# A change to a kernel

A Trainium2 kernel in Tile. Each change is traced through the code before it is run; then its result is given, and at the end why.

## The inputs

From the reference program:

~~~python
D_MODEL = 2048
BATCH = 1
SEQ = 512
DEPTH = 2
DEC_BATCH = 1
DEC_SEQ = 64
PAST_LEN = 128
CHUNK = 64
N_EVEN = (DEPTH + 1) // 2
N_ODD = DEPTH // 2
A_HEADS = 8
A_HEAD_DIM = 128
A_WIDTH = A_HEADS * A_HEAD_DIM
IDX_HEADS = 16
IDX_DIM = 64
IDX_W_SCALE = (IDX_HEADS * IDX_DIM) ** -0.5
TOPK_MAX = 256
A_QBLOCK = 32
N_BUCKETS = 32
MAX_DISTANCE = 128
B_HEAD_DIM = 64
B_WIDTH = D_MODEL
B_HEADS = B_WIDTH // B_HEAD_DIM
B_GROUPS = 4
B_HPG = B_HEADS // B_GROUPS
B_STATE = 128
CONV_W = 4
B_CONV_DIM = B_WIDTH + 2 * B_GROUPS * B_STATE
DT_MIN = 1e-3
DT_MAX = 1e-1
C_HEADS = 16
Q_LORA = 512
KV_LORA = 512
QK_NOPE = 128
QK_ROPE = 64
V_DIM = 128
C_WIDTH = C_HEADS * V_DIM
ROPE_THETA = 10000.0
MLA_SCALE = (QK_NOPE + QK_ROPE) ** -0.5
C_QBLOCK = 128
ALPHA = (2 * DEPTH) ** 0.25
BETA = (8 * DEPTH) ** -0.25
EPS = 1e-5
SPLIT0 = (A_WIDTH, A_WIDTH, A_WIDTH, A_WIDTH, IDX_HEADS * IDX_DIM, IDX_DIM, IDX_HEADS, B_WIDTH, B_CONV_DIM, B_HEADS)
W_IN0 = sum(SPLIT0)
~~~

The reference program's inputs, by name, type and shape:

~~~text
x_prompt: float32 [1, 512, 2048]
x_sample: float32 [1, 64, 2048]
cache_a_k: float32 [1, 1, 128, 8, 128]
cache_a_v: float32 [1, 1, 128, 8, 128]
cache_a_kidx: float32 [1, 1, 128, 64]
state_b_conv: float32 [1, 1, 3, 3072]
state_b_ssm: float32 [1, 1, 32, 64, 128]
cache_c_latent: float32 [1, 1, 128, 512]
cache_c_krope: float32 [1, 1, 128, 64]
t5_bias: float32 [32, 8]
w_in0: float32 [1, 2048, 10352]
w_out0: float32 [1, 3072, 2048]
conv_w: float32 [1, 4, 3072]
conv_b: float32 [1, 3072]
dt_bias: float32 [1, 32]
a_log: float32 [1, 32]
d_skip: float32 [1, 32]
ssm_norm_w: float32 [1, 2048]
ln0_g: float32 [1, 2048]
ln0_b: float32 [1, 2048]
w_in1: float32 [1, 2048, 3136]
q_norm_w: float32 [1, 512]
kv_norm_w: float32 [1, 512]
w_uq: float32 [1, 512, 3072]
w_ukv: float32 [1, 512, 4096]
w_out1: float32 [1, 2048, 2048]
ln1_g: float32 [1, 2048]
ln1_b: float32 [1, 2048]
~~~

## The kernel

This version passes the check below. Parts that the changes do not touch are left out, as marked.

~~~python
import math
from contextlib import ExitStack
import numpy as np
import concourse.bass as bass
import concourse.tile as tile
from concourse import mybir
from concourse._compat import with_exitstack
import concourse._compat as _compat
def _warn_once_fixed(msg, *args, **kwargs):
    kwargs.pop("level", None)
    pass
_compat.warn_once_per_call_stack = _warn_once_fixed
_compat.log.warn_once_per_call_stack = _warn_once_fixed
try:
    import concourse.bass as _b
    _b.log.warn_once_per_call_stack = _warn_once_fixed
except Exception:
    pass
F32 = mybir.dt.float32
F32R = mybir.dt.float32r
I32 = mybir.dt.int32
AF = mybir.ActivationFunctionType
OP = mybir.AluOpType
AX = mybir.AxisListType
PSUM = bass.MemoryType.PSUM
DRAM = bass.MemoryType.DRAM
T = 576
TP = 512
TS = 64
HALF = 288
PAST = 128
NEG = -1e30
SENT = -3.0e38
INVIS = -2.5e38
ALPHA = (2 * 2) ** 0.25
EPS = 1e-5
A_SCALE = 128 ** -0.5
C_SCALE = 192 ** -0.5
IW_SCALE = (16 * 64) ** -0.5
G_ID, G_VIS, G_ONE = 0, 128, 256
G_LN = 384
G_QN = G_LN + 64
G_KVN = G_QN + 4
G_NORM = G_KVN + 4
G_D = G_NORM + 16
GC = G_D + 16
L_TRI, L_CEN, L_UP = 0, 128, 256
L_CW = 384
L_CB = L_CW + 96
L_ST = L_CB + 24
L_DTB = L_ST + 72
L_AL = L_DTB + 32
LC = L_AL + 32
def dram_ap(t, off, ap):
    return bass.AP(tensor=t.tensor, offset=t.offset + off, ap=ap)
@with_exitstack
def tile_step(ctx, tc, io, units, n_units):
    nc = tc.nc
    V, A, PL, PE, SP = nc.vector, nc.scalar, nc.gpsimd, nc.tensor, nc.sync
    gp = ctx.enter_context(tc.tile_pool(name="gp", bufs=1))
    wp = ctx.enter_context(tc.tile_pool(name="wp", bufs=4))
    xp = ctx.enter_context(tc.tile_pool(name="xp", bufs=1))
    sm = ctx.enter_context(tc.tile_pool(name="sm", bufs=4))
    pp = ctx.enter_context(tc.tile_pool(name="pp", bufs=2, space=PSUM))
    dp = ctx.enter_context(tc.tile_pool(name="dp", bufs=1, space=DRAM))
    mixs = dp.tile([24, 128, T], F32, name="mixs")
    ys = dp.tile([16, 128, T], F32, name="ys")
    gts = dp.tile([16, 128, T], F32, name="gts")
    gsc = dp.tile([8, 128, 640], F32, name="gsc")
    rows = dp.tile([2, 32, T], F32, name="rows")
    krs = dp.tile([64, T], F32, name="krs")
    qrs = dp.tile([8, 128, T], F32, name="qrs")
    wts = {}
    def w_load(u):
        if u >= n_units or ("raw", u) in wts:
            return
        off, n = units[u]
        raw = wp.tile([128, 1024], F32, name="wraw", tag="wraw", bufs=2)
        SP.dma_start(raw[:, :n], dram_ap(io["wall"], off, [[n, 128], [1, n]]))
        wts["raw", u] = raw
    def w_split(u):
        if u >= n_units or ("hi", u) in wts:
            return
        w_load(u)
        n = units[u][1]
        raw = wts["raw", u]
        hi = wp.tile([128, 1024], F32R, name="whi", tag="whi")
        lo = wp.tile([128, 1024], F32R, name="wlo", tag="wlo")
        A.copy(hi[:, :n], raw[:, :n])
        V.tensor_sub(lo[:, :n], raw[:, :n], hi[:, :n].bitcast(F32))
        wts["hi", u], wts["lo", u] = hi, lo
        wts["raw", u] = None
    def w_part(u, q, load):
        if ("raw", u) not in wts:
            wts["raw", u] = wp.tile([128, 1024], F32, name="wraw", tag="wraw", bufs=2)
            wts["hi", u] = wp.tile([128, 1024], F32R, name="whi", tag="whi")
            wts["lo", u] = wp.tile([128, 1024], F32R, name="wlo", tag="wlo")
        c = slice(256 * q, 256 * q + 256)
        raw, hi, lo = (wts[a, u] for a in ("raw", "hi", "lo"))
        if load:
            SP.dma_start(raw[:, c], dram_ap(io["wall"], units[u][0] + 256 * q, [[1024, 128], [1, 256]]))
        else:
            A.copy(hi[:, c], raw[:, c])
            V.tensor_sub(lo[:, c], raw[:, c], hi[:, c].bitcast(F32))
    def w_get(u):
        w_split(u)
        w_split(u + 1)
        return wts["hi", u], wts["lo", u]
    def w_ahead(u):
        w_split(u + 2)
        w_load(u + 3)
        w_load(u + 4)
    bg = []
    width = [2]
    def spawn(g):
        bg.append(g)
        return g
    def tick(n=1):
        for _ in range(n):
            for g in list(bg[:width[0]]):
                try:
                    next(g)
                except StopIteration:
                    bg.remove(g)
    def drain():
        while bg:
            tick()
    ucur = [0]
    def take():
        ucur[0] += 1
        return ucur[0] - 1
    def mm3(out, hi, lo, xh, xl, start, stop):
        for a, b, s in ((hi, xh, 0), (hi, xl, 1), (lo, xh, 2)):
            for hf in range(2):
                PE.matmul(out(hf), a, b(hf), start=start and s == 0, stop=stop and s == 2)
    def psd():
        return pp.tile([128, 2, 512], F32, name="pd", tag="d")
    def pss():
        return pp.tile([128, 512], F32, name="ps", tag="s")
    def pst():
        return pp.tile([128, 512], F32, name="pt", tag="t")
    def dense_block(mv, nk, post, m=128):
        ps = psd()
        for u8 in range(nk // 8):
            u = take()
            hi, lo = w_get(u)
            for q in range(2):
                for kk in range(4 * q, 4 * q + 4):
                    k = u8 * 8 + kk
                    xh, xl = mv(k)
                    mm3(lambda hf: ps[:m, hf, :HALF], hi[:, kk * 128:kk * 128 + m], lo[:, kk * 128:kk * 128 + m],
                        lambda hf: xh[:, hf * HALF:(hf + 1) * HALF], lambda hf: xl[:, hf * HALF:(hf + 1) * HALF],
                        k == 0, k == nk - 1)
                if q == 0:
                    w_ahead(u)
                else:
                    wts["hi", u] = wts["lo", u] = None
                if not (q == 1 and u8 == nk // 8 - 1):
                    tick()
        post(ps)
        tick()
    def dense_pair(mv, nk, posts, pre=None):
        pss_ = [psd(), psd()]
        for u8 in range(nk // 8):
            us = [take(), take()]
            ww = []
            for u in us:
                w_split(u)
                ww.append((wts["hi", u], wts["lo", u]))
            w_load(us[1] + 1)
            for kk in range(8):
                k = u8 * 8 + kk
                if pre is not None:
                    pre(k)
                xh, xl = mv(k)
                for ps, (hi, lo) in zip(pss_, ww):
                    mm3(lambda hf: ps[:, hf, :HALF], hi[:, kk * 128:kk * 128 + 128], lo[:, kk * 128:kk * 128 + 128],
                        lambda hf: xh[:, hf * HALF:(hf + 1) * HALF], lambda hf: xl[:, hf * HALF:(hf + 1) * HALF],
                        k == 0, k == nk - 1)
                if kk == 0:
                    w_split(us[1] + 1)
                    w_load(us[1] + 2)
                if kk % 2 == 1 and k < nk - 1:
                    tick()
            for u in us:
                wts["hi", u] = wts["lo", u] = None
        for ps, post in zip(pss_, posts):
            post(ps)
            tick()
    def dense_halves(mv, nk, nb, post, pre=None):
        us = [[0] * (nk // 8) for _ in range(nb)]
        for u8 in range(nk // 8):
            for b in range(nb):
                u = take()
                w_split(u)
                us[b][u8] = u
        pb = [psd() for _ in range(nb)]
        for hf in range(2):
            c = slice(hf * HALF, hf * HALF + HALF)
            for k in range(nk):
                if pre is not None:
                    pre(k, hf)
                x_h, x_l = mv(k)
                w = slice(128 * (k % 8), 128 * (k % 8) + 128)
                for b in range(nb):
                    hi, lo = wts["hi", us[b][k // 8]], wts["lo", us[b][k // 8]]
                    for i, (a, x) in enumerate(((hi, x_h), (hi, x_l), (lo, x_h))):
                        PE.matmul(pb[b][:, hf, :HALF], a[:, w], x[:, c], start=(k == 0 and i == 0),
                                  stop=(k == nk - 1 and i == 2))
                if k % 4 == 3:
                    tick()
            for b in range(nb):
                post(b, hf, pb[b][:, hf, :HALF])
        for b in range(nb):
            for u in us[b]:
                wts["hi", u] = wts["lo", u] = None
    def ev(ps):
        return ps[:, :, :HALF]
    def two(ap):
        return ap.rearrange("p (h n) -> p h n", h=2)
    cg = gp.tile([128, GC], F32, name="cg")
    ident = cg[:, G_ID:G_ID + 128]
    onecol = cg[:, G_ONE:G_ONE + 1]
    def stat_rows(srcs, count, ln, c0, n, outs):
        tiles = [(c, min(128, c0 + n - c)) for c in range(c0, c0 + n, 128)]
        w = len(tiles)
        p = pst()
        for j, s in enumerate(srcs):
            for i, (c, m) in enumerate(tiles):
                PE.matmul(p[:m, j * 8 + i:j * 8 + i + 1], s[:, c:c + m], onecol, start=True, stop=True)
        st = sm.tile([128, 6, 8], F32, name="st", tag="st", bufs=2)
        V.memset(st, 1.0)
        ns = len(srcs)
        last = tiles[-1][1]
        for q1, i0, i1 in ((128, 0, w - 1), (last, w - 1, w)):
            V.tensor_scalar(st[:q1, 0:ns, i0:i1], p[:q1, 0:16].rearrange("p (a b) -> p a b", b=8)[:, :ns, i0:i1],
                            1.0 / count, None, op0=OP.mult)
        x, r, t = st[:, 5, 0:w], st[:, 3, 0:w], st[:, 4, 0:w]
        mean, nm = st[:, 0, 0:w], st[:, 2, 0:w]
        if ln:
            V.tensor_mul(nm, mean, mean)
            V.scalar_tensor_tensor(x, st[:, 1, 0:w], EPS, nm, op0=OP.add, op1=OP.subtract)
            V.tensor_scalar(nm, mean, -1.0, None, op0=OP.mult)
        else:
            V.tensor_scalar(x, mean, EPS, None, op0=OP.add)
        V.tensor_scalar(t.bitcast(I32), x.bitcast(I32), 1, None, op0=OP.logical_shift_right)
        V.tensor_scalar(r.bitcast(I32), t.bitcast(I32), -1, 0x5f3759df, op0=OP.mult, op1=OP.add)
        for _ in range(3):
            V.scalar_tensor_tensor(t, r, -0.5, r, op0=OP.mult, op1=OP.mult)
            V.tensor_mul(t, t, x)
            V.scalar_tensor_tensor(r, t, 1.5, r, op0=OP.add, op1=OP.mult)
        yield
        for v, o in zip((r, nm), outs):
            p1 = pss()
            p2 = pst() if n > 512 else None
            for i, (c, m) in enumerate(tiles):
                d = p1[:, c - c0:c - c0 + m] if i < 4 else p2[:, :m]
                PE.matmul(d, v[:m, i:i + 1].to_broadcast([m, 128]), ident[:m, :m], start=True, stop=True)
            k = min(n, 512)
            A.copy(o[:, c0:c0 + k], p1[:, :k])
            if n > 512:
                V.tensor_copy(o[:, c0 + 512:c0 + n], p2[:, :n - 512])
        yield
    def softmax_parts(big, npt, qk, vn, vs, out, ready=lambda: True):
        S, PT = {}, {}
        for step in range(7):
# ... lines 267 to 269 left out
            if 0 <= j < 5:
                s = S.pop(j)
                p = pst()
                pt = big.tile([128, 512], F32, name="pt", tag="pt", bufs=npt)
# ... lines 274 to 297 left out
    def normalise(s, n, rows_, nm, scale=1.0, src=None):
        sums = sm.tile([128, 2], F32, name="sums", tag="sums")
        A.activation(s[:rows_, :n], (s if src is None else src)[:rows_, :n], AF.Exp, bias=nm[:rows_], scale=scale,
                     accum_out=sums[:rows_, 0:1])
        V.reciprocal(sums[:rows_, 1:2], sums[:rows_, 0:1])
        V.tensor_scalar(s[:rows_, :n], s[:rows_, :n], sums[:rows_, 1:2], None, op0=OP.mult)
    fpool = [tc.alloc_tile_pool(name="fp", bufs=20)]
    lp = tc.alloc_tile_pool(name="lp", bufs=1, side="right")
    def f():
        return fpool[0].tile([128, 584], F32, name="f", tag="f")
    xh = [xp.tile([128, T], F32R, name=f"xh{k}") for k in range(16)]
    xl = [xp.tile([128, T], F32R, name=f"xl{k}") for k in range(16)]
    cl = lp.tile([128, LC], F32, name="cl")
    xraw = {}
    def x_load(k):
        if k < 16:
            xraw[k] = f()
            SP.dma_start(xraw[k][:, :T], io["xT"][k])
    def x_split(k):
        r = xraw.pop(k)
        A.copy(xh[k], r[:, :T])
        V.tensor_sub(xl[k], r[:, :T], xh[k].bitcast(F32))
# ... lines 320 to 327 left out
    fo = io["o"]
    W = {}
# ... lines 330 to 334 left out
    dtn = lp.tile([128, 5, 32], F32, name="dtn")
    ncn = lp.tile([128, 5, 32], F32, name="ncn")
    etl = lp.tile([128, 5, 32], F32, name="etl")
    ela = lp.tile([128, 5, 32], F32, name="ela")
    def post_b0(ps):
# ... lines 340 to 348 left out
        for src, n in ((ikp, 512), (iks, 192)):
            h = lp.tile([128, 512], F32R, name="ikh", tag="xdt", bufs=5)
            l = lp.tile([128, 512], F32R, name="ikl", tag="xdt", bufs=5)
# ... lines 352 to 356 left out
    def small_proj(b):
# ... lines 358 to 376 left out
        A.activation(z, z, AF.Exp, scale=-1.0)
        V.tensor_scalar(w, z, 2.0, None, op0=OP.add)
# ... lines 379 to 384 left out
        V.scalar_tensor_tensor(q, q, 1.0, z, op0=OP.add, op1=OP.mult)
        V.tensor_scalar(w, dtx, 0.0, None, op0=OP.max)
        V.scalar_tensor_tensor(dtn, q, 2.0, w, op0=OP.mult, op1=OP.add)
# ... lines 388 to 394 left out
        for a, (m, dst) in enumerate(((cen, ncn), (up, etl), (one, ela))):
            PE.matmul(p[:, a * 160:a * 160 + 128], m, adt[:, 0:4, :], start=True, stop=True)
            mm = 128 if a == 2 else 64
            PE.matmul(p[:mm, a * 160 + 128:a * 160 + 160], m[:64, :mm], adt[:64, 4, :], start=True, stop=True)
        for a, dst in enumerate((ncn, etl, ela)):
            for rr, c0, c1 in ((128, 0, 4), (128 if a == 2 else 64, 4, 5)):
                A.activation(dst[:rr, c0:c1],
                             p[:rr, a * 160:(a + 1) * 160].rearrange("p (i c) -> p i c", c=32)[:, c0:c1],
                             AF.Copy if a == 0 else AF.Exp, scale=-1.0 if a == 0 else 1.0)
        yield
        for a, m in enumerate((cen, tri)):
            p, p2 = pss(), pst()
            for i in range(4):
                PE.matmul(p[:32, i * 128:(i + 1) * 128], adt[:, i, :], m, start=True, stop=True)
            PE.matmul(p2[:32, 0:64], adt[:64, 4, :], m[:64, :64], start=True, stop=True)
            r = f()
            fn = AF.Copy if a == 0 else AF.Exp
# ... lines 412 to 415 left out
    def idx_pair(j, iq):
        for par in range(2):
            h = 2 * j + par
            pr = slice(64 * par, 64 * par + 64)
            for i in (1, 2, 3):
                n = 128 * (i + 1)
                p = pss()
                qs = slice(i * 128, (i + 1) * 128)
                PE.matmul(p[:, :n], iq[par][:, qs], ikh[0][:, 0:n], start=True, stop=False)
                PE.matmul(p[:, :n], iq[par][pr, qs], ikl[0][pr, 0:n], start=False, stop=True)
                parts = [(p[:, :n], W[i][:, :n], iwn[:, i, h:h + 1])]
                if i == 1:
                    PE.matmul(p[:64, 256:448], iq[par][:, 512:576], ikh[1][:, 0:192], start=True, stop=False)
                    PE.matmul(p[:64, 256:448], iq[par][pr, 512:576], ikl[1][pr, 0:192], start=False, stop=True)
                    parts.append((p[:64, 256:448], W[1][:64, 256:448], iwn[:64, 4, h:h + 1]))
                r = f()
                for src, dst, w in parts:
# ... lines 433 to 438 left out
                yield
        idx_done.append(j)
    idx_done = []
    def topk():
# ... lines 443 to 447 left out
        for s, n in jobs:
            pr = s.shape[0]
            for r in range(n):
                m8 = sm.tile([128, 8], F32, name="m8", tag="m8", bufs=2)
# ... lines 452 to 456 left out
            yield
        topk_done.append(1)
    topk_done = []
    def t5_prep():
# ... lines 461 to 465 left out
        for h in range(8):
            p, p2 = pss(), pst()
            col = e2[:32, 128 + h:129 + h].to_broadcast([32, 128])
            PE.matmul(p, col, e1[:32, 0:512], start=True, stop=True)
            PE.matmul(p2[:, 0:128], col, e2[:32, 0:128], start=True, stop=True)
            r, r2 = f(), f()
            V.tensor_copy(r[:, 0:512], p)
# ... lines 473 to 475 left out
            yield
    mvx = lambda k: (xh[k], xl[k])
    iqs = {}
    def post_iq(j):
        def post(ps):
# ... lines 481 to 483 left out
            X_ = []
            for par in range(2):
                x = lp.tile([128, T], F32R, name="iqx", tag="RG"[par], bufs=2)
                a, b = (slice(0, 64), slice(64, 128))[::1 if par == 0 else -1]
                pv = ps[a, :, :HALF]
                A.copy(two(x[a]), pv)
                V.tensor_sub(two(x[b]), pv, two(x[a].bitcast(F32)))
                X_.append(x)
            spawn(idx_pair(j, X_))
            if j == 7:
                spawn(topk())
        return post
    def pre_x(k):
        if k < 8 and k % 2 == 0:
            for u in range(2):
                w_part(u, k // 2, False)
        x_split(k)
        x_load(k + 8)
    dense_pair(mvx, 16, [post_b0, post_iq(0)], pre=pre_x)
    spawn(t5_prep())
    width[0] = 2
    for j in range(1, 8):
        dense_block(mvx, 16, post_iq(j))
        tick()
    bco = lp.tile([128, 24, 2, 3], F32, name="bco")
    X = {}
    def post_conv(cb, key):
        def post(ps):
            raw = f()
            PL.memset(raw[:, 0:3], 0.0)
            PL.tensor_scalar(raw[:, 515:518], cl[:, L_ST + 3 * cb:L_ST + 3 * cb + 3], 1.0, None, op0=OP.mult)
            A.copy(raw[:, 3:291], ps[:, 0, 0:288])
            A.copy(raw[:, 291:515], ps[:, 1, 0:224])
            A.copy(raw[:, 518:582], ps[:, 1, 224:288])
            PL.tensor_scalar(bco[:, cb, 0, :], raw[:, 512:515], 1.0, None, op0=OP.mult)
            PL.tensor_scalar(bco[:, cb, 1, :], raw[:, 579:582], 1.0, None, op0=OP.mult)
            acc = f()
            a = acc[:, :579]
# ... lines 522 to 530 left out
    cw2 = lp.tile([128, 120], F32, name="cw2")
    V.tensor_scalar(cw2, cl[:, L_CW:L_CW + 120], 0.5, None, op0=OP.mult)
    cw, cbias = cw2[:, 0:96], cw2[:, 96:120]
    def silu_from(ps, dst=None):
        zh, th = f(), f()
        A.activation(two(zh[:, :T]), ev(ps), AF.Copy, scale=0.5)
        A.activation(th[:, :T], zh[:, :T], AF.Tanh)
        V.scalar_tensor_tensor(zh[:, :T], th[:, :T], 1.0, zh[:, :T], op0=OP.add, op1=OP.mult)
        return zh
    def post_z(key):
        def post(ps):
            X[key] = silu_from(ps)
        return post
    def hslot():
        return lp.tile([128, 512], F32, name="hst", tag="hst", bufs=5)
    def ssd(g):
        B_, C_ = X.pop(("B", g)), X.pop(("C", g))
        col = lambda i: slice(128 * i, 128 * i + 128) if i < 4 else slice(515, 579)
        hs0 = hslot()
        SP.dma_start(hs0, io["ssm"][:, 512 * g:512 * g + 512])
        cbm = lp.tile([128, 576], F32, name="cbm", tag="cbm", bufs=1)
        tri = cl[:, L_TRI:L_TRI + 128]
        p, p2 = pss(), pst()
        for i in range(4):
            PE.matmul(p[:, i * 128:(i + 1) * 128], B_[:, col(i)], C_[:, col(i)], start=True, stop=True)
        PE.matmul(p2[:64, 0:64], B_[:, col(4)], C_[:, col(4)], start=True, stop=True)
        V.tensor_mul(cbm[:, 0:512].rearrange("p (i n) -> p i n", n=128), p.rearrange("p (i n) -> p i n", n=128),
                     tri[:, None, :].to_broadcast([128, 4, 128]))
        V.tensor_mul(cbm[:64, 512:576], p2[:64, 0:64], tri[:64, :64])
        yield
        bn = lp.tile([128, 640], F32, name="bn", tag="bn", bufs=1)
# ... lines 562 to 567 left out
        yield
        hsl = slice(8 * g, 8 * g + 8)
        v8 = lambda ap: ap.rearrange("p (h d) -> p h d", d=64)
        xdt = []
        for i in range(5):
# ... lines 573 to 576 left out
            xd = lp.tile([128, 512], F32, name="xdt", tag="xdt", bufs=5)
            V.tensor_mul(v8(xd[:m]), v8(p[:m]), dtn[:m, i, hsl].unsqueeze(2).to_broadcast([m, 8, 64]))
            xdt.append(xd)
            yield
        hst = {4: hs0}
        for i in (4, 0, 1, 2, 3):
            m = 128 if i < 4 else 64
            x2 = lp.tile([128, 512], F32, name="tmp", tag="tmp", bufs=2)
            PL.tensor_mul(v8(x2[:m]), v8(xdt[i][:m]), etl[:m, i, hsl].unsqueeze(2).to_broadcast([m, 8, 64]))
            yield
            p = pss()
            PE.matmul(p, bn[:m, i * 128:(i + 1) * 128], x2[:m], start=True, stop=True)
            hn = hslot()
            if i == 0:
                A.copy(hn, p)
            else:
                h0 = hst[4] if i == 4 else hst[i]
                PL.tensor_mul(v8(hn), v8(h0), ela[:, i, hsl].unsqueeze(2).to_broadcast([128, 8, 64]))
                V.tensor_add(hn, hn, p)
            if i in (3, 4):
                SP.dma_start(fo["ssm"][0 if i == 3 else 1, :, 512 * g:512 * g + 512], hn)
            else:
                hst[i + 1] = hn
# ... lines 600 to 602 left out
        for j in range(4):
            G_ = []
            ea = lp.tile([128, T], F32, name="ea", tag="ea", bufs=1)
# ... lines 606 to 608 left out
            for par in range(2):
                h = 8 * g + 2 * j + par
                R = lp.tile([128, T], F32, name="R", tag="R", bufs=2)
                SP.dma_start(R, dram_ap(rows[0], h * T, [[0, 128], [1, T]]))
                G = lp.tile([128, T], F32, name="G", tag="G", bufs=2)
                for i in range(5):
                    m = 128 if i < 4 else 64
                    cs = slice(128 * i, 128 * i + m)
                    V.tensor_scalar(G[:m, cs], R[:m, cs], ncn[:m, i, h:h + 1], 0.0, op0=OP.add, op1=OP.min)
                A.activation(G[:, 0:512], G[:, 0:512], AF.Exp)
                A.activation(G[:64, 512:576], G[:64, 512:576], AF.Exp)
                V.tensor_mul(G[:, 0:512], G[:, 0:512], cbm[:, 0:512])
                V.tensor_mul(G[:64, 512:576], G[:64, 512:576], cbm[:64, 512:576])
                G_.append(G)
            xt = X.pop(("x", g, j))
            xd = lp.tile([128, T], F32, name="tmp", tag="tmp", bufs=2)
            dcol = cg[:, G_D + 4 * g + j:G_D + 4 * g + j + 1]
            PL.tensor_scalar(xd[:, 0:512], xt[:, 0:512], dcol, None, op0=OP.mult)
            PL.tensor_scalar(xd[:, 512:576], xt[:, 515:579], dcol, None, op0=OP.mult)
            yield
            pa, pi = pss(), pst()
            for i in range(4):
                for par in range(2):
                    PE.matmul(pa[64 * par:64 * par + 64, 128 * i:128 * i + 128],
                              xdt[i][:, 128 * j + 64 * par:128 * j + 64 * par + 64],
                              G_[par][:, 128 * i:128 * i + 128], start=True, stop=True)
            for par in range(2):
                PE.matmul(pi[64 * par:64 * par + 64, 448:512],
                          xdt[4][:64, 128 * j + 64 * par:128 * j + 64 * par + 64],
                          G_[par][:64, 512:576], start=True, stop=True)
            for i in range(1, 5):
                m = 128 if i < 4 else 64
                PE.matmul(pi[:, 128 * (i - 1):128 * (i - 1) + m], hst[i][:, 128 * j:128 * j + 128], C_[:, col(i)],
                          start=True, stop=True)
            y = f()
            V.tensor_add(y[:, 0:512], pa, xd[:, 0:512])
            V.tensor_add(y[:, 512:576], pi[:, 448:512], xd[:, 512:576])
            t1 = lp.tile([128, 448], F32, name="tmp", tag="tmp", bufs=2)
            V.tensor_mul(t1, pi[:, 0:448], ea[:, 128:576])
            PL.tensor_add(y[:, 128:576], y[:, 128:576], t1)
            while ("z", g, j) not in X:
                yield
            zt = X.pop(("z", g, j))
            PL.tensor_mul(y[:, :T], y[:, :T], zt[:, :T])
            if sqs is None:
                sqs = f()
                A.activation(sqs[:, :T], y[:, :T], AF.Square)
            else:
                sq = f()
                A.activation(sq[:, :T], y[:, :T], AF.Square)
                PL.tensor_add(sqs[:, :T], sqs[:, :T], sq[:, :T])
            ys_[j] = y
            yield
        rb = f()
        rg = stat_rows([sqs], 512, False, 0, T, [rb])
        next(rg)
        yield
        next(rg)
        for j in range(4):
            y = ys_[j]
            nw = cg[:, G_NORM + 4 * g + j:G_NORM + 4 * g + j + 1]
            V.scalar_tensor_tensor(y[:, :T], y[:, :T], nw, rb[:, :T], op0=OP.mult, op1=OP.mult)
            SP.dma_start(mixs[4 * g + j], y[:, :T])
        yield
    width[0] = 2
    for g in range(4):
        dense_block(mvx, 16, post_conv(16 + g, ("B", g)))
        dense_block(mvx, 16, post_conv(20 + g, ("C", g)))
        for j in range(4):
            dense_block(mvx, 16, post_conv(4 * g + j, ("x", g, j)))
        if g == 3:
            SP.dma_start(fo["bconv"], bco)
        spawn(ssd(g))
        for j in range(4):
            dense_block(mvx, 16, post_z(("z", g, j)))
    ATT = {}
    def post_a(kind, h):
        def post(ps):
            if kind == "g":
                ATT["g", h] = silu_from(ps)
                return
            t = f()
            A.copy(two(t[:, :T]), ev(ps))
            ATT[kind, h] = t
            if kind == "k":
                SP.dma_start(fo["ak"][h], t[:, :T])
            if kind == "v":
                SP.dma_start(fo["av"][h], t[:, :T])
        return post
    def attn_a(h, ap_):
        assert topk_done
        q, k, v = (ATT.pop((c, h)) for c in "qkv")
        ck = ap_.tile([128, 128], F32, name="ck", tag="ck", bufs=2)
        cv = ap_.tile([128, 128], F32, name="cv", tag="cv", bufs=2)
# ... lines 703 to 706 left out
        BM = [f(), f(), f()]
        PL.tensor_add(BM[2][:, 0:512], Th[:, 0:512], W[3][:, 0:512])
        PL.tensor_add(BM[1][:, 0:384], Th[:, 128:512], W[2][:, 0:384])
        PL.tensor_add(BM[0][:, 0:256], Th[:, 256:512], W[1][:, 0:256])
        PL.tensor_add(BM[0][:64, 256:448], Th[:64, 256:448], W[1][:64, 256:448])
        PL.tensor_add(BM[1][:, 384:512], Th[:, 384:512], cg[:, G_VIS:G_VIS + 128])
        bias = {0: BM[1][:, 384:512], 1: BM[0][:, 0:256], 2: BM[1][:, 0:384], 3: BM[2][:, 0:512], 4: BM[0][:64, 256:448]}
        p, p2 = pss(), pst()
        for i in range(4):
# ... lines 716 to 719 left out
        vs = ap_.tile([64, 128], F32, name="vs", tag="vs", bufs=2)
        A.copy(vs, p2[:64, 0:128])
        yield
        def qk(i):
            p = pss()
            if i < 4:
                n, r = 128 * (i + 1), 128
                PE.matmul(p[:, :n], q[:, i * 128:(i + 1) * 128], k[:, 0:n], start=True, stop=True)
            else:
                n, r = 192, 64
                PE.matmul(p[:64, 0:128], q[:, 512:576], ck, start=True, stop=True)
                PE.matmul(p[:64, 128:192], q[:, 512:576], k[:, 512:576], start=True, stop=True)
            s = f()
            V.scalar_tensor_tensor(s[:r, :n], p[:r, :n], A_SCALE, bias[i], op0=OP.mult, op1=OP.add)
            nm = sm.tile([128, 1], F32, name="nm", tag="nm")
            V.tensor_reduce(nm[:r], s[:r, :n], axis=AX.X, op=OP.max, negate=True)
            normalise(s, n, r, nm)
            return s
        def out(j, o):
            g = ATT["g", h]
            c = slice(128 * j, 128 * j + 128) if j < 4 else slice(512, 576)
            V.tensor_mul(g[:, c], o, g[:, c])
            if j == 4:
                ATT.pop(("g", h))
                SP.dma_start(mixs[16 + h], g[:, :T])
        for _ in softmax_parts(ap_, 4, qk, lambda kt: vn[:, kt * 128:(kt + 1) * 128],
# ... lines 746 to 752 left out
    for kind, h in order:
        dense_block(mvx, 16, post_a(kind, h))
        if kind == "v":
            if ap_ is None:
                drain()
                lp.release()
                ap_ = tc.alloc_tile_pool(name="apool", bufs=1, side="right", reuse_waits="tile")
            spawn(attn_a(h, ap_))
    ar = []
    arp = []
    mraw = {}
    def m_load(k):
        if k < 24 and k not in mraw:
            mraw[k] = f()
            SP.dma_start(mraw[k][:, :T], mixs[k])
    def pre_m(k):
        if k == 16:
            drain()
            for i in W:
                W[i] = None
            ap_.release()
            arp.append(tc.alloc_tile_pool(name="arp", bufs=1, side="right", reuse_waits="tile"))
            ar.extend(arp[0].tile([128, T if a < 8 else 704], F32R, name=f"ar{a}") for a in range(16))
        m_load(k)
        if k != 15:
            m_load(k + 1)
        r = mraw.pop(k)
        h, l = mvm(k)
        A.copy(h[:, :T], r[:, :T])
        V.tensor_sub(l[:, :T], r[:, :T], h[:, :T].bitcast(F32))
    def mvm(k):
        return (xh[k], xl[k]) if k < 16 else (ar[k - 16][:, :T], ar[k - 8][:, :T])
    Y, XR = {}, {}
    S12 = []
    def res_load(o, src):
        if o < 16 and o not in XR:
            XR[o] = f()
            SP.dma_start(XR[o][:, :T], src[o])
            if src is ys:
                c = G_LN + 16 + o
                A.activation(XR[o][:, :T], XR[o][:, :T], AF.Identity, bias=cg[:, c:c + 1])
    def post_out(o, src):
        def post(ps, c=slice(0, T), eng=PL):
            if o not in Y:
                res_load(o, src)
                Y[o] = f()
            x, y = XR[o], Y[o]
            n = c.stop - c.start
            v = two if n == T else (lambda ap: ap)
            V.scalar_tensor_tensor(v(y[:, c]), v(x[:, c]), ALPHA, ev(ps) if n == T else ps, op0=OP.mult, op1=OP.add)
            if not S12:
                S12.extend([f(), f()])
                A.copy(S12[0][:, :T], y[:, :T])
                A.activation(S12[1][:, :T], y[:, :T], AF.Square)
            else:
                A.activation(x[:, c], y[:, c], AF.Square)
                eng.tensor_add(S12[0][:, c], S12[0][:, c], y[:, c])
                eng.tensor_add(S12[1][:, c], S12[1][:, c], x[:, c])
            if c.stop == T:
                XR[o] = None
            if 1 < o + 1 < 16:
                res_load(o + 1, src)
        return post
    def ln_stats(hf):
        if not LNR:
            LNR.extend([f(), f()])
        g = stat_rows(S12, 2048, True, hf * HALF, HALF, LNR)
        next(g)
        next(g)
    def ln_tile(o, hf, lc, eng):
        y = Y[o][:, hf * HALF:hf * HALF + HALF]
        rb, nm = (r[:, hf * HALF:hf * HALF + HALF] for r in LNR)
        eng.tensor_add(y, y, nm)
        c = G_LN + 32 * lc + o
        V.scalar_tensor_tensor(y, y, cg[:, c:c + 1], rb, op0=OP.mult, op1=OP.mult)
        return y, cg[:, c + 16:c + 17]
    def out_last(o0):
        posts = {}
        def post(b, hf, ps):
            o = o0 + b
            if o not in posts:
                posts[o] = post_out(o, o_src[0])
            posts[o](ps, slice(hf * HALF, hf * HALF + HALF), V)
            if o == 15:
                ln_stats(hf)
        return post
    LNR = []
    o_src = [io["xT"]]
    dense_pair(mvm, 24, [post_out(0, io["xT"]), post_out(1, io["xT"])], pre=pre_m)
    for o in range(2, 15):
        dense_block(mvm, 24, post_out(o, io["xT"]))
    dense_halves(mvm, 24, 1, out_last(15))
    S12.clear()
    ready = [0]
    def ln0_tile(o, hf):
        t, b = ln_tile(o, hf, 0, V if o % 4 == 3 else PL)
        c = slice(hf * HALF, hf * HALF + HALF)
        A.activation(xh[o][:, c], t, AF.Identity, bias=b)
        V.scalar_tensor_tensor(xl[o][:, c], t, b, xh[o][:, c].bitcast(F32), op0=OP.add, op1=OP.subtract)
        if hf == 1:
            SP.dma_start(ys[o], Y[o][:, :T])
    def pre_y(k, hf):
        while ready[0] < 16 * hf + min(16, k + 3):
            ln0_tile(ready[0] % 16, ready[0] // 16)
            ready[0] += 1
    CQ = {}
    def post_c(kind, j):
        def post(ps):
            t = f()
            A.copy(two(t[:, :T]), ev(ps))
            CQ[kind, j] = t
            if j == 3:
                spawn(c_norm(kind))
        return post
    def c_norm(kind):
        ts_ = [CQ.pop((kind, j)) for j in range(4)]
        s = f()
        A.activation(s[:, :T], ts_[0][:, :T], AF.Square)
        for j in range(1, 4):
            q = f()
            A.activation(q[:, :T], ts_[j][:, :T], AF.Square)
            PL.tensor_add(s[:, :T], s[:, :T], q[:, :T])
        yield
        yield
        rb = f()
        rg = stat_rows([s], 512, False, 0, T, [rb])
        next(rg)
        yield
        next(rg)
        yield
        for j in range(4):
            t = ts_[j]
            c = (G_QN if kind == "q" else G_KVN) + j
            V.scalar_tensor_tensor(t[:, :T], t[:, :T], cg[:, c:c + 1], rb[:, :T], op0=OP.mult, op1=OP.mult)
            if kind == "q":
                h, l = ar[j], ar[4 + j]
                A.copy(h[:, :T], t[:, :T])
                V.tensor_sub(l[:, :T], t[:, :T], h[:, :T].bitcast(F32))
            else:
                SP.dma_start(fo["lat"][j], t[:, :T])
                h, l = ar[8 + j], ar[12 + j]
                p = f()
                SP.dma_start(p[:, 0:128], io["latp"][j])
                for d0, d1, src in ((0, 512, t[:, 0:512]), (640, 704, t[:, 512:576]), (512, 640, p[:, 0:128])):
                    A.copy(h[:, d0:d1], src)
                    V.tensor_sub(l[:, d0:d1], src, h[:, d0:d1].bitcast(F32))
            yield
    def swap_halves(dst, src, n):
        for b in range(0, n, 64):
            SP.dma_start(dst[b:b + 32, :T], src[b + 32:b + 64, :T])
            SP.dma_start(dst[b + 32:b + 64, :T], src[b:b + 32, :T])
    ropet = []
    def rope(t, sw, n):
        if not ropet:
            for a in range(2):
                ropet.append(f())
                SP.dma_start(ropet[a][:, :T], io["rope"][:, a])
        PL.tensor_mul(sw[:n, :T], sw[:n, :T], ropet[1][:n, :T])
        V.tensor_mul(t[:n, :T], t[:n, :T], ropet[0][:n, :T])
        V.tensor_add(t[:n, :T], t[:n, :T], sw[:n, :T])
    def post_kr(ps):
        t, sw = f(), f()
        A.copy(two(t[:64, :T]), ev(ps)[:64])
        swap_halves(sw, t, 64)
        rope(t, sw, 64)
        SP.dma_start(fo["krope"], t[:64, :T])
        SP.dma_start(krs, t[:64, :T])
    def post_gate(j):
        def post(ps):
            g = silu_from(ps)
            SP.dma_start(gts[j], g[:, :T])
        return post
    cq01 = [f(), f()]
    def post_c01(b, hf, ps):
        A.copy(cq01[b][:, hf * HALF:hf * HALF + HALF], ps)
        CQ["q", b] = cq01[b]
    dense_halves(mvx, 16, 2, post_c01, pre=pre_y)
    Y.clear()
    LNR.clear()
    for j in (2, 3):
        dense_block(mvx, 16, post_c("q", j))
    for j in range(4):
        dense_block(mvx, 16, post_c("kv", j))
    dense_block(mvx, 16, post_kr, m=64)
    for j in range(16):
        dense_block(mvx, 16, post_gate(j))
    cqh, cql, lah, lal = ar[0:4], ar[4:8], ar[8:12], ar[12:16]
    def half_unit(ps, hi, lo, base, mh, ml, n):
        for k in range(4):
            w = slice(base + 128 * k, base + 128 * k + 128)
            mm3(lambda hf: ps[:, hf, :n], hi[:, w], lo[:, w],
                lambda hf: mh[k][:, hf * n:(hf + 1) * n], lambda hf: ml[k][:, hf * n:(hf + 1) * n], k == 0, k == 3)
            if k == 1:
                tick()
    for p_ in range(8):
        if p_ % 2 == 0:
            u = take()
            hi, lo = w_get(u)
        ps = psd()
        half_unit(ps, hi, lo, 512 * (p_ % 2), cqh, cql, HALF)
        if p_ % 2 == 0:
            w_ahead(u)
        t, sw = f(), f()
        A.copy(two(t[:, :T]), ev(ps))
        swap_halves(sw, t, 128)
        rope(t, sw, 128)
        SP.dma_start(qrs[p_], t[:, :T])
        tick()
    drain()
    ropet.clear()
    fpool[0].release()
    cp = tc.alloc_tile_pool(name="cp", bufs=2, reuse_waits="tile")
    tok = [(128 * i, 128) for i in range(5)] + [(640, 64)]
    done = {}
    krh = cp.tile([128, 704], F32R, name="krh", bufs=1)
    krl = cp.tile([128, 704], F32R, name="krl", bufs=1)
    for d0, n, src in ((0, 512, krs[:, 0:512]), (512, 128, io["krp"]), (640, 64, krs[:, 512:576])):
        r = cp.tile([128, 512], F32, name="s", tag="s", bufs=2)
        SP.dma_start(r[0:64, :n], src)
        SP.dma_start(r[64:128, :n], src)
        A.copy(krh[:, d0:d0 + n], r[:, :n])
        V.tensor_sub(krl[:, d0:d0 + n], r[:, :n], krh[:, d0:d0 + n].bitcast(F32))
    def attn_c(h, knh, knl, qr, vn):
        par = h % 2
        pr = slice(64 * par, 64 * par + 64)
        vc = slice(128 * par, 128 * par + 128)
        g = cp.tile([128, T], F32, name="gate", tag="gate", bufs=1)
        SP.dma_start(g, gts[h])
        def qk(i):
            p = pss()
            if i < 4:
                n, r, q0, k0 = 128 * (i + 1), 128, 128 * i, 0
            else:
                n, r, q0, k0 = 192, 64, 512, 512
            qs, ks = slice(q0, q0 + r), slice(k0, k0 + n)
            PE.matmul(p[:r, :n], xh[h][:, qs], knh[:, ks], start=True, stop=False)
            PE.matmul(p[:r, :n], xh[h][:, qs], knl[:, ks], start=False, stop=False)
            PE.matmul(p[:r, :n], xl[h][:, qs], knh[:, ks], start=False, stop=False)
            PE.matmul(p[:r, :n], qr[:, qs], krh[:, ks], start=False, stop=False)
            PE.matmul(p[:r, :n], qr[pr, qs], krl[pr, ks], start=False, stop=True)
            if i < 4:
                V.memset(p[0:64, 128 * i + 64:128 * i + 128], NEG)
            nm = sm.tile([128, 2], F32, name="nmc", tag="nmc")
            V.tensor_reduce(nm[:r, 0:1], p[:r, :n], axis=AX.X, op=OP.max)
            V.tensor_scalar(nm[:r, 1:2], nm[:r, 0:1], -C_SCALE, None, op0=OP.mult)
            s = cp.tile([128, 512], F32, name="s", tag="s", bufs=2)
            normalise(s, n, r, nm[:, 1:2], scale=C_SCALE, src=p)
            return s
        def out(j, o):
            c = slice(128 * j, 128 * j + 128) if j < 4 else slice(512, 576)
            V.tensor_mul(g[:, c], o, g[:, c])
            if j == 4:
                A.copy(xh[h], g)
                V.tensor_sub(xl[h], g, xh[h].bitcast(F32))
                done[h] = 1
        for _ in softmax_parts(cp, 2, qk, lambda kt: vn[:, kt, vc],
                               lambda a: vn[:, 4, vc] if a == 0 else vn[:64, 5, vc], out):
            yield
    def need(h):
        while h >= 0 and h not in done:
            tick()
    width[0] = 1
    for pr_ in range(8):
        u = take()
        hi, lo = w_get(u)
        for par in range(2):
            h = 2 * pr_ + par
            ps = psd()
            half_unit(ps, hi, lo, 512 * par, cqh, cql, HALF)
            A.copy(two(xh[h]), ev(ps))
            V.tensor_sub(two(xl[h]), ev(ps), two(xh[h].bitcast(F32)))
            if par == 0:
                w_ahead(u)
            tick()
        t = cp.tile([128, T], F32, name="t", tag="t", bufs=1)
        SP.dma_start(t, qrs[pr_])
        qrx = []
        for par in range(2):
            x = cp.tile([128, T], F32R, name="qrx", tag="qrx", bufs=4)
            a, b = (slice(0, 64), slice(64, 128))[::1 if par == 0 else -1]
            A.copy(x[a], t[a])
            V.tensor_sub(x[b], t[a], x[a].bitcast(F32))
            qrx.append(x)
        u = take()
        hi, lo = w_get(u)
        kns = []
        for par in range(2):
            ps = psd()
            half_unit(ps, hi, lo, 512 * par, lah, lal, 352)
            need(2 * pr_ + par - 2)
            kh = cp.tile([128, 704], F32R, name="knh", tag="knh", bufs=2)
            kl = cp.tile([128, 704], F32R, name="knl", tag="knl", bufs=2)
            A.copy(two(kh), ps[:, :, :352])
            V.tensor_sub(two(kl), ps[:, :, :352], two(kh.bitcast(F32)))
            kns.append((kh, kl))
            if par == 0:
                w_ahead(u)
            tick()
        u = take()
        hi, lo = w_get(u)
        need(2 * pr_ - 3)
        vn = cp.tile([128, 6, 256], F32, name="vn", tag="vn", bufs=2)
        for tt in range(3):
            ps = psd()
            for hf in range(2):
                c0, m = tok[2 * tt + hf]
                for k in range(4):
                    w = slice(256 * k, 256 * k + 256)
                    for s, (a, b) in enumerate(((lah, hi), (lal, hi), (lah, lo))):
                        PE.matmul(ps[:m, hf, :256], a[k][:, c0:c0 + m], b[:, w], start=(k == 0 and s == 0),
                                  stop=(k == 3 and s == 2))
                if tt == 1 and hf == 0:
                    w_ahead(u)
                if hf == 0:
                    tick()
            if tt < 2:
                A.copy(vn[:, 2 * tt:2 * tt + 2], ps[:, :, :256])
            else:
                A.copy(vn[:, 4], ps[:, 0, :256])
                A.copy(vn[:64, 5], ps[:64, 1, :256])
            tick()
        for par in range(2):
            spawn(attn_c(2 * pr_ + par, *kns[par], qrx[par], vn))
    def pre_o(k):
        need(k)
        if k == 15:
            drain()
            cp.release()
            fpool[0] = tc.alloc_tile_pool(name="fq", bufs=20, reuse_waits="tile")
    XR.clear()
    o_src[0] = ys
    dense_pair(mvx, 16, [post_out(0, ys), post_out(1, ys)], pre=pre_o)
    for o in range(2, 14):
        dense_block(mvx, 16, post_out(o, ys))
    dense_halves(mvx, 16, 2, out_last(14))
    for hf in range(2):
        for o in range(16):
            t, b = ln_tile(o, hf, 1, PL if o % 3 == 2 else V)
            A.activation(t, t, AF.Identity, bias=b)
            SP.dma_start(fo["y"][o, :, hf * HALF:hf * HALF + HALF], t)
    fpool[0].release()
    arp[0].release()
_A = 1024
_COLS0 = {"q": 0, "k": _A, "v": 2 * _A, "g": 3 * _A, "iq": 4 * _A, "ik": 5 * _A, "iw": 5 * _A + 64,
          "z": 5 * _A + 80, "x": 5 * _A + 80 + 2048, "dt": 5 * _A + 80 + 2048 + 3072}
def _blk(w, cols):
    b = w[:, cols]
    if b.shape[1] < 128:
        b = np.concatenate([b, np.zeros((b.shape[0], 128 - b.shape[1]), b.dtype)], axis=1)
    return b.reshape(-1, 128, 128)
def _units_of(b):
    return [b[8 * i:8 * i + 8].transpose(1, 0, 2).reshape(128, 1024) for i in range(b.shape[0] // 8)]
def _pack_weights(w_in0, w_out0, w_in1, w_uq, w_ukv, w_out1):
    c = _COLS0
    r = lambda a, n=128: list(range(a, a + n))
    units = []
    def pair(b1, b2):
        for a, b in zip(_units_of(b1), _units_of(b2)):
            units.extend((a, b))
    b0 = _blk(w_in0, r(c["ik"], 64) + r(c["dt"], 32) + r(c["iw"], 16))
    pair(b0, _blk(w_in0, r(c["iq"])))
    for j in range(1, 8):
        units.extend(_units_of(_blk(w_in0, r(c["iq"] + 128 * j))))
    for g in range(4):
        xs = [c["x"] + 2048 + 128 * g, c["x"] + 2560 + 128 * g]
        xs += [c["x"] + 512 * g + 128 * j for j in range(4)] + [c["z"] + 512 * g + 128 * j for j in range(4)]
        for o in xs:
            units.extend(_units_of(_blk(w_in0, r(o))))
    order = []
    for h in range(7):
        order += [("q", h), ("k", h), ("v", h), ("g", h)]
    order = order[:-1] + [("q", 7), ("k", 7), ("v", 7), ("g", 6), ("g", 7)]
    for kind, h in order:
        units.extend(_units_of(_blk(w_in0, r(c[kind] + 128 * h))))
    wo = np.concatenate([w_out0[1024:], w_out0[:1024]], axis=0)
    pair(_blk(wo, r(0)), _blk(wo, r(128)))
    for o in range(2, 16):
        units.extend(_units_of(_blk(wo, r(128 * o))))
    pair(_blk(w_in1, r(0)), _blk(w_in1, r(128)))
    for o in range(2, 8):
        units.extend(_units_of(_blk(w_in1, r(128 * o))))
    units.extend(_units_of(_blk(w_in1, r(1024, 64))))
    for o in range(16):
        units.extend(_units_of(_blk(w_in1, r(1088 + 128 * o))))
    half = lambda w, cols: w[:, cols].reshape(4, 128, -1).transpose(1, 0, 2).reshape(128, -1)
    qr = [half(w_uq, sum((r(192 * h + 128, 64) for h in (2 * p, 2 * p + 1)), [])) for p in range(8)]
    for p in range(0, 8, 2):
        units.append(np.concatenate(qr[p:p + 2], axis=1))
    for p in range(8):
        hs = (2 * p, 2 * p + 1)
        units.append(np.concatenate([half(w_uq, r(192 * h)) for h in hs], axis=1))
        units.append(np.concatenate([half(w_ukv, r(256 * h)) for h in hs], axis=1))
        units.append(half(w_ukv, sum((r(256 * h + 128) for h in hs), [])))
    pair(_blk(w_out1, r(0)), _blk(w_out1, r(128)))
    for o in range(2, 14):
        units.extend(_units_of(_blk(w_out1, r(128 * o))))
    pair(_blk(w_out1, r(128 * 14)), _blk(w_out1, r(128 * 15)))
    table, off = [], 0
    for u in units:
        table.append((off, u.shape[1]))
        off += u.size
    return np.concatenate([u.reshape(-1) for u in units]), table
def _bucket(rel):
    n = abs(rel)
    b = n if n < 8 else 7 + sum(n >= t for t in (8, 12, 16, 23, 32, 46, 64, 91))
    return b + (16 if rel < 0 else 0)
def _layout(i):
# ... lines 1160 to 1170 left out
    vis = np.where((idx[:, None] < 64) & (idx[None, :] >= 64), f32(NEG), f32(0)).astype(f32)
    a["cg"] = np.concatenate([ident, vis, np.ones((128, 128), f32), col(i["ln0_g"][0]), col(i["ln0_b"][0]),
                              col(i["ln1_g"][0]), col(i["ln1_b"][0]), col(i["q_norm_w"][0]), col(i["kv_norm_w"][0]),
                              col(i["ssm_norm_w"][0]), col(np.repeat(i["d_skip"][0], 64))], axis=1)
# ... lines 1175 to 1197 left out
_OUTS = {"y": (16, 128, T), "ak": (8, 128, T), "av": (8, 128, T), "kidx": (64, T), "bconv": (128, 24, 2, 3),
         "ssm": (2, 128, 2048), "lat": (4, 128, T), "krope": (64, T)}
def _unlayout(r):
    c = np.ascontiguousarray
    def both(a, shape):
        a = a.reshape(-1, T).T
        return c(a[:TP]).reshape((TP,) + shape), c(a[TP:]).reshape((TS,) + shape)
    yp, ys = both(r["y"], (2048,))
    kp, ks = both(r["ak"], (8, 128))
    vp, vs = both(r["av"], (8, 128))
# ... lines 1208 to 1212 left out
    n = lambda a: a[None, None]
    return (yp[None], ys[None], n(kp), n(ks), n(vp), n(vs), n(ip), n(is_), n(bc[0]), n(bc[1]), n(sm[0]), n(sm[1]),
            n(lp), n(ls), n(rp), n(rs))
def kernel(**inputs):
# ... lines 1217 to 1222 left out
    io = {k: nc.dram_tensor(f"in_{k}", v.shape, _mybir.dt.from_np(v.dtype), kind="ExternalInput").ap()
          for k, v in arrays.items()}
    io["o"] = {k: nc.dram_tensor(f"out_{k}", s, F32, kind="ExternalOutput").ap() for k, s in _OUTS.items()}
    with _tile.TileContext(nc, schedule_with_timeline_sim=True) as tc:
        tile_step(tc, io, table, len(table))
    r = _run(nc, [{f"in_{k}": v for k, v in arrays.items()}], core_ids=[0])
    return _unlayout({k: np.asarray(r.results[0][f"out_{k}"]) for k in _OUTS})
~~~

## The check

Each version is built for the chip and then run in the instruction-level simulator with its race detector on. The run must end, and the outputs must be finite and agree with the reference within bounds. A version can fail by a data race, a semaphore race, a deadlock, NaN or inf, wrong values, a read of memory that it has not written, or a refusal by the build. The simulator fills memory that was never written with NaN and refuses most reads of bytes that still belong to an earlier tile. Tile gives a tile its slot at its first write; tiles of one tag take their slots in the order in which the code first writes them, while other ready work may be reordered; a deadlock over slots is found when the kernel is built.

## Change 1, to the kernel above

~~~diff
--- before.py
+++ after.py
@@ -1084,12 +1084,56 @@
     dense_pair(mvx, 16, [post_out(0, ys), post_out(1, ys)], pre=pre_o)
     for o in range(2, 14):
         dense_block(mvx, 16, post_out(o, ys))
-    dense_halves(mvx, 16, 2, out_last(14))
-    for hf in range(2):
+    us = [[0, 0], [0, 0]]
+    for u8 in range(2):
+        for b in range(2):
+            us[b][u8] = take()
+            w_split(us[b][u8])
+    LNR.extend([f(), f()])
+    with tc.manual_schedule():
+        pb = [psd(), psd()]
+        posts = [post_out(14, ys), post_out(15, ys)]
+        def mm_half(hf, k0, k1):
+            c = slice(hf * HALF, hf * HALF + HALF)
+            for k in range(k0, k1):
+                w = slice(128 * (k % 8), 128 * (k % 8) + 128)
+                for b in range(2):
+                    hi, lo = wts["hi", us[b][k // 8]], wts["lo", us[b][k // 8]]
+                    for i, (m, x) in enumerate(((hi, xh[k]), (hi, xl[k]), (lo, xh[k]))):
+                        PE.matmul(pb[b][:, hf, :HALF], m[:, w], x[:, c], start=(k == 0 and i == 0),
+                                  stop=(k == 15 and i == 2))
+        def sums(hf):
+            for b in range(2):
+                posts[b](pb[b][:, hf, :HALF], slice(hf * HALF, hf * HALF + HALF), V)
+        def norm(hf, o):
+            c = slice(hf * HALF, hf * HALF + HALF)
+            y = Y[o][:, c]
+            eng = PL if o % 3 == 2 else V
+            eng.tensor_add(y, y, LNR[1][:, c])
+            eng.tensor_mul(y, y, LNR[0][:, c])
+            j = G_LN + 32 + o
+            A.activation(y, y, AF.Identity, scale=cg[:, j:j + 1], bias=cg[:, j + 16:j + 17])
+            SP.dma_start(fo["y"][o, :, c], y)
+        mm_half(0, 0, 16)
+        sums(0)
+        st0 = stat_rows(S12, 2048, True, 0, HALF, LNR)
+        mm_half(1, 0, 3)
+        next(st0)
+        mm_half(1, 3, 8)
+        next(st0)
+        mm_half(1, 8, 16)
+        for o in range(8):
+            norm(0, o)
+        sums(1)
+        st1 = stat_rows(S12, 2048, True, HALF, HALF, LNR)
+        for o in range(8, 11):
+            norm(0, o)
+        next(st1)
+        next(st1)
+        for o in range(11, 16):
+            norm(0, o)
         for o in range(16):
-            t, b = ln_tile(o, hf, 1, PL if o % 3 == 2 else V)
-            A.activation(t, t, AF.Identity, bias=b)
-            SP.dma_start(fo["y"][o, :, hf * HALF:hf * HALF + HALF], t)
+            norm(1, o)
     fpool[0].release()
     arp[0].release()
 _A = 1024
~~~

### Trace

1. The diff, in order.
 - The `dense_halves(mvx, 16, 2, out_last(14))` call is replaced by four `take`/`w_split` calls (tags `whi`, `wlo`, `wraw`) and `LNR.extend([f(), f()])` (tag `f`).
 - `with tc.manual_schedule():` now wraps the rest of the work.
 - `pb = [psd(), psd()]` takes both slots of PSUM tag `d`.
 - `mm_half` does the matmuls over a k range for one half. `sums` runs the posts.
 - `norm` replaces `ln_tile`, with gain and bias applied on ScalarE and the result stored to `fo["y"]`.
 - The issue order interleaves `stat_rows` steps with matmuls, and puts `norm(0, 0..7)` before `sums(1)`.

2. Weights. For b, u8 the order of `take()` is u8=0: b0, b1; u8=1: b0, b1. `_pack_weights` ends with `pair(_blk(... 14), _blk(... 15))`, which emits alternating units, so `us[0]=[u, u+2]` and `us[1]=[u+1, u+3]`. That matches. Four hi and four lo tiles fill `bufs=4`. The last `dense_block` sets its own entries to None, and its matmuls precede these. All four splits stand before the manual block, so their slots come from matmuls already written. This place is sound.

3. Matmul arithmetic. `mm_half(0,0,16)` has start at k=0, i=0 and stop at k=15, i=2. Half 1 is split into 0..3, 3..8 and 8..16, covering each k once with one start. `pb[b]` is [128, 2, 512] fp32, so each hf is one 2 KiB bank. With b=0,1 there are four separate banks, and no start of one group clears another's bits. `stat_rows` between the pieces writes tags `t` and `s`, which are other banks. PSUM totals 4+2+2 = 8 banks.

4. Is `norm` the same function? Before: (y+nm)·g·rb, then +b. Now: (y+nm)·rb, then `Identity` with scale g and bias b. The columns are `j = G_LN+32+o` for gain and `j+16` for bias, equal to `G_LN + 32*lc + o` at lc=1. The Trainium skill's ScalarE page gives func(scale·in+bias) with [128,1] pointer operands, so the operands are legal. GpSimd touches only SBUF tiles here. Values agree.

5. Posts. `post_out(14)` at half 0: 14 is not in Y, `XR[14]` was loaded at the end of `post_out(13)`, `Y[14] = f()`. At its end 1 < 15 < 16, so `res_load(15)` takes `XR[15]`. `post_out(15)` makes `Y[15]`. At half 1 both are in Y, `c.stop == T`, and `XR[o] = None`. The half argument selects `ps` directly since n = 288. Indices hold.

6. Are there enough slots of tag `f`? The pool is `fq` with `bufs=20`. It was opened at `pre_o(15)`, after `XR.clear()`, and the earlier layer did `S12.clear()`, `Y.clear()` and `LNR.clear()`. Count after `post_out(13)`: Y[0..13] = 14, S12 = 2, XR[14] = 1, total 17. In `sums(0)`: Y[14] makes 18, XR[15] makes 19, Y[15] makes 20. The Square goes into x, so no further tile is taken. The pool is exactly full.

7. The next first writes in the tag are LNR[0] and LNR[1], whose `f()` calls stood earlier but whose slot comes at the first write. `st0 = stat_rows(...)` runs nothing on creation. The first `next(st0)` does the row sums and the small vector work. The second `next(st0)`, after `mm_half(1, 3, 8)`, does `A.copy(o[:, c0:c0 + k], p1[:, :k])` into LNR[0] and then LNR[1]. These want slots 21 and 22.

8. Which tile could free one? Y[o] is read again by `norm(1, o)` at the very end. S12 is read by `st1` and written by `sums(1)`. XR[14] and XR[15] are last touched in `sums(1)`: `V.scalar_tensor_tensor(... x ...)`, `A.activation(x[:, c], y[:, c], AF.Square)` and the `eng.tensor_add` that reads x. All 20 holders therefore have an access later than the second `next(st0)`. The earliest release is XR[14], after its half 1 work in `sums(1)`.

9. How did the passing code manage? It had the same count: `ln_stats(0)` wrote LNR with XR[14] and XR[15] still live. There, ordinary scheduling applied. The copy into LNR could stay unissued while the half 1 matmuls and posts, which do not read LNR, went ahead and released XR. Tag order was still respected, since no other `f` tile is first written after LNR. So the overcommitment was resolved by reordering other ready work.

10. Does the new code keep that freedom? `tc.manual_schedule()` is not defined in the printed lines. Its name, and the hand interleaving of `mm_half` pieces with `next(st0)`, mean that the instructions are kept in the written order. On ScalarE the order is: copy to LNR[0], copy to LNR[1], activations of `norm(0, 0..7)`, then the Square of `sums(1)` on XR[14]. The copy needs the release of an XR tile. That release needs the Square, which stands behind the copy on the same engine. ScalarE is strict FIFO by the Trainium skill's PSUM page. On VectorE likewise, `norm(0, 0)` needs LNR and stands before the `scalar_tensor_tensor` of `sums(1)`. The cycle closes on two engines.

11. Could extending LNR before the block reserve slots early? No: the slot is given at the first write, and nothing writes LNR before the second `next(st0)`. Even an early reservation would only move the shortage: LNR would hold 18 and 19 after the 17 of step 6, leaving one slot for Y[14], XR[15] and Y[15].

12. Remaining places. `stat_rows` for st1 uses `st` with `bufs=2` and two calls, which fits. `sums(1)` writes S12 columns 288..575 while st0 read columns 0..287, so those do not overlap. Final `fpool[0].release()` and `arp[0].release()` are unchanged. The left-out part of `softmax_parts` does not touch tag `f` here, since `attn_c` passes it `cp` and `pre_o` drains it before `fq` opens.

13. Weighing. Arithmetic, banks, weight order and operands close. The one fault is the slot cycle: 20 live tiles in 20 slots, two more first-written before the instruction that frees any of them, in a block whose order is fixed as written. It would be met when the build allocates slots, before any value is computed. The doubt left is only whether the manual block permits some reordering across `sums(1)`. The forecast is a deadlock found at build.

Verdict before the run: it deadlocks (chance of passing: 8 in 100).

### Result

The version deadlocked.

~~~text
DeadlockException: Deadlock detected!
Tile f_24638 (needed by I-24830, InstTensorCopy from kernel.py::260) is waiting for a slot of tag 'f' (without tag= or offset=, a tile's tag is its name) of pool 'fq' (bufs=20); all of that tag's slots are held by f_23201, f_23203, f_23204, f_23210, f_23335, f_23452, f_23569, f_23686, f_23803, f_23920, f_24037, f_24154, f_24271, f_24388, f_24505, f_24622, f_24627, f_24740, f_24745, f_24748.
If the tiles on a line above must be live at the same time, raise bufs= for their tag or give some of them another tag.
  line 1270, in kernel: with _tile.TileContext(nc, schedule_with_timeline_sim=True) as tc:
~~~

## Trying a fix

Steps 6 to 10 found this. The message's 20 holders fill pool fq exactly as step 6 counts, and f_24638, needed by I-24830 at line 260, is the LNR write of step 7. This repair supplies slots 21 and 22: fq gets bufs=22.

~~~diff
--- before.py
+++ after.py
@@ -1079,5 +1079,5 @@
             drain()
             cp.release()
-            fpool[0] = tc.alloc_tile_pool(name="fq", bufs=20, reuse_waits="tile")
+            fpool[0] = tc.alloc_tile_pool(name="fq", bufs=22, reuse_waits="tile")
     XR.clear()
     o_src[0] = ys
~~~

The peak is 17 + 3 + 2 = 22 tiles, so no write of tag f waits on XR. The risk is space: 22 × 2336 bytes plus 40960 for arp is 92352 per partition, while fp beside the printed tiles of lp already took at least 94368 with the same base pools. It should fit. What remains is a second fault inside the manual block that the deadlock hid. Chance of passing: 88 in 100.

The patched version passed the check.

The pass confirms that 22 slots of tag `f` both fit and suffice. The try's phrase that no write of tag `f` waits on XR holds only for XR[14] and XR[15]: the pool takes 36 tiles of that tag in all, so later writes still reuse the slots of earlier XR tiles, whose last accesses stand before them. It was not run on a chip. The patch cures the shortage for the check and gives up only 2 × 2336 = 4672 bytes per partition, with the change kept whole. The first layer's `ln_stats(0)` still needs 16 + 2 + 1 + 2 = 21 tiles in the 20 slots of `fp`. It builds there, under free scheduling.

## Why change 1 failed

The rule comes from the stated check: a tile takes its slot at its first write, so where each engine's order is fixed, some holder's last access must not stand behind the first write that needs its slot, on the same engine or through other work that waits for that write. Before the change, half 1 did not need LNR and could be ordered ahead, which freed both XR tiles. `tc.manual_schedule()` evidently keeps the written order; its definition is not printed.

On a chip. The build stops while the instructions are being ordered, so no program exists and nothing reaches a chip.

The trace in hindsight. The forecast was right. Steps 6 to 8 decided it, and they hold. Step 10 read the meaning of `tc.manual_schedule()` from its name, a guess that the result supports. Step 9's account of why the old order built also rests on the scheduler's freedom and is not shown by the message. The build stop did not test steps 2 to 5, but the patched version keeps those lines and passed.

To carry over. When a block is moved from free scheduling to a fixed order, count the live tiles of each tag at every first write, and where they already fill the slots, check that the last access to some holder does not stand behind that first write, on the same engine or through other work that waits for that write. A pool that was overcommitted but rescued by reordering locks if the fixed order puts every release behind the waiting first write, on the same engine or through other work that waits for that write.
